# A change to a kernel

A Trainium2 kernel in Tile for eight cores. Each change is traced through the code before it is run; then its result is given, and at the end why.

## The inputs

From the reference program:

~~~python
D_MODEL = 1024
BATCH = 1
SEQ = 1024
DEPTH = 1
RET_HEADS = 4
RET_DK = 128
RET_DV = 256
RET_CHUNK = 128
GLA_HEADS = 4
GLA_DK = 128
GLA_DV = 256
GLA_RANK = 16
GLA_TAU = 16.0
GLA_LOG_GATE_MIN = -1.0
GLA_CHUNK = 64
SWA_Q_HEADS = 16
SWA_KV_HEADS = 4
SWA_HEAD_DIM = 64
SWA_WINDOW = 128
N_BRANCH = 3
BRANCH_WIDTH = RET_HEADS * RET_DV
D_FF = -(-8 * D_MODEL // (3 * 256)) * 256
NORM_EPS = 1e-6
GN_EPS = 1e-5
IN_SPLITS = (
    RET_HEADS * RET_DK, RET_HEADS * RET_DK, RET_HEADS * RET_DV, RET_HEADS * RET_DV,
    GLA_HEADS * GLA_DK, GLA_HEADS * GLA_DK, GLA_HEADS * GLA_DV, GLA_HEADS * GLA_DV, GLA_RANK,
    SWA_Q_HEADS * SWA_HEAD_DIM, SWA_KV_HEADS * SWA_HEAD_DIM, SWA_KV_HEADS * SWA_HEAD_DIM,
    N_BRANCH * D_MODEL,
)
D_IN = sum(IN_SPLITS)
kernel_name = "hybrid_retnet_gla_swa_gated_block"
_drawn_inputs = setup_float32
def setup_float32(seed: int = 0) -> dict:
    key = jax.random.key(0)
    ks = jax.random.split(key, 17)
    f32 = jnp.float32
    def nrm(k, shape, scale):
        return jax.random.normal(k, shape, f32) * scale
    def gain(k, n):
        return 1.0 + nrm(k, (DEPTH, n), 0.05)
    return {
        'x': nrm(ks[0], (BATCH, SEQ, D_MODEL), 1.0),
        'norm_mix_pre': gain(ks[1], D_MODEL),
        'norm_mix_post': gain(ks[2], D_MODEL),
        'w_in': nrm(ks[3], (DEPTH, D_MODEL, D_IN), D_MODEL ** -0.5),
        'ret_norm_w': gain(ks[4], RET_HEADS * RET_DV),
        'ret_norm_b': nrm(ks[5], (DEPTH, RET_HEADS * RET_DV), 0.02),
        'gla_w_alpha2': nrm(ks[6], (DEPTH, GLA_RANK, GLA_HEADS * GLA_DK), GLA_RANK ** -0.5),
        'gla_b_alpha': nrm(ks[7], (DEPTH, GLA_HEADS * GLA_DK), 0.1),
        'gla_norm_w': gain(ks[8], GLA_HEADS * GLA_DV),
        'attn_sinks': nrm(ks[9], (DEPTH, SWA_Q_HEADS), 0.5),
        'w_branch': nrm(ks[10], (DEPTH, N_BRANCH, BRANCH_WIDTH, D_MODEL), BRANCH_WIDTH ** -0.5),
        'w_out': nrm(ks[11], (DEPTH, D_MODEL, D_MODEL), D_MODEL ** -0.5),
        'norm_ffn_pre': gain(ks[12], D_MODEL),
        'norm_ffn_post': gain(ks[13], D_MODEL),
        'ffn_w_gate': nrm(ks[14], (DEPTH, D_MODEL, D_FF), D_MODEL ** -0.5),
        'ffn_w_up': nrm(ks[15], (DEPTH, D_MODEL, D_FF), D_MODEL ** -0.5),
        'ffn_w_down': nrm(ks[16], (DEPTH, D_FF, D_MODEL), D_FF ** -0.5),
    }
def setup_float32(seed=0):
    import zlib
    import numpy as np
    out = dict(_drawn_inputs(seed))
    spreads = {}
    factors = {'ret_norm_b': 4.897, 'attn_sinks': 3.247}
    for name, (base, spread) in spreads.items():
        noise = np.random.default_rng([zlib.crc32(name.encode()), seed]).standard_normal(out[name].shape)
        drawn = base * np.exp(spread * noise) if base else spread * noise
        out[name] = __import__('jax').numpy.asarray(drawn.astype(out[name].dtype))
    for name, factor in factors.items():
        out[name] = (out[name] * factor).astype(out[name].dtype)
    return out
def setup_inputs():
    return {k: jnp.asarray(v).astype(jnp.bfloat16) for k, v in setup_float32(0).items()}
~~~

## The kernel

This version passes the check below. Parts that the changes do not touch are left out, as marked.

~~~python
# ... lines 1 to 6 stand in the diff
U8 = mybir.dt.int8
ACT = mybir.ActivationFunctionType
ALU = mybir.AluOpType
AX = mybir.AxisListType
S = 1024
D = 1024
NT = 8
KD = 8
DFF = 2816
NF = DFF // 128
NEG = -1.0e30
GROUP = [list(range(8))]
# ... lines 19 to 24 left out
OFF = {}
def _lay(start, items):
    for name, kb in items:
        OFF[name] = int(start)
# ... lines 29 to 35 stand in the diff
_lay(OFF["wbr1"], [("za", 4), ("zm", 4), ("bcum", 4), ("junka", 2), ("junkv", 2)])
_e = _lay(Z1, [("hT", 16), ("wqk", 4), ("wvg", 8), ("wsq", 2), ("wskv", 3.25), ("wgt", 6), ("setup", 0.5)])
assert _e <= Z2
_e = _lay(Z2, [("vt", 4), ("ga_t", 4), ("gb_t", 4), ("sdec", 4), ("edec", 4), ("einv", 4),
               ("L", 8), ("P", 8), ("smask", 2), ("bias", 2), ("AT", 2), ("cmask", 0.5),
               ("sqz", 4), ("svz", 4), ("gaT", 2), ("qdT", 2), ("kiT", 2), ("skT", 2),
# ... lines 42 to 45 left out
_lay(OFF["edec"], [("msgl", 4)])
_lay(OFF["wout"], [("PT", 4)])
_lay(OFF["smask"], [("kit", 2)])
_lay(OFF["gaT"], [("y", 2)])
# ... lines 50 to 59 stand in the diff
    return {
        "ret_norm_w": (None, head),
        "ret_norm_b": (None, head),
        "gla_norm_w": (None, head),
# ... lines 64 to 67 left out
def kernel(tc, ins, outs):
    nc = tc.nc
    out = outs[0]
    pid_sp = nc.sync.partition_id()
    pid_dve = nc.vector.partition_id()
    x = ins["x"][0]
# ... lines 74 to 77 left out
    ):
        small = [SMALL0]
        seen = {}
        def kt(shape, dt, name, bufs=1):
            free = math.prod(shape[1:]) * mybir.dt.size(dt)
            off = OFF.get(name, seen.get(name))
            if off is None:
                off = seen[name] = small[0]
                small[0] += -(-free // 32) * 32 * bufs
                assert small[0] <= SMALL1, (name, small[0])
            return keep.tile(shape, dt, name=name, tag=name, bufs=bufs, offset=off)
        def bank(shape, dt=F32, name="mm", tag="mm", bufs=8):
            return psp.tile(shape, dt, name=name, tag=tag, bufs=bufs)
        wbr = [None, None, None]
        ident = kt([128, 128], BF16, "ident")
        mhalf = kt([128, 8], F32, "mhalf")
        msgg = kt([128, 8, 3, 128], BF16, "msgg")
        msgs = kt([128, 8, 128], BF16, "msgs")
# ... lines 96 to 105 stand in the diff
            tc.manual_schedule(engines={ET.PE, ET.Activation, ET.DVE, ET.Pool, ET.SP}),
            tc.collective(
                replica_groups=GROUP, shared_outs=[rcvg[:], rcvs[:], rcvl[:]], sems=3
# ... lines 109 to 120 stand in the diff
            nc.sync.dma_start(
                out=wskv[:, :, 128:192], in_=w_in[:, :, bass.ds(C_SK + 256 + kv_off, 64)]
            )
            alpha2 = kt([16, 128], BF16, "alpha2")
            nc.sync.dma_start(out=alpha2[:], in_=ins["gla_w_alpha2"][0])
            balpha = kt([128, 1], BF16, "balpha")
            nc.sync.dma_start(out=balpha[:], in_=ins["gla_b_alpha"].rearrange("o p -> p o"))
            lnw = kt([128, 3, 256], BF16, "lnw")
            for i, nm in enumerate(("ret_norm_w", "ret_norm_b", "gla_norm_w")):
                nc.sync.dma_start(out=lnw[:, i, :], in_=ins[nm][0:1, :].to_broadcast([128, 256]))
            sink = kt([128, 2], BF16, "sink")
            nc.sync.dma_start(out=sink[:], in_=ins["attn_sinks"][0:1, :].to_broadcast([128, 2]))
            wsq = kt([128, KD, 128], BF16, "wsq")
            nc.sync.dma_start(out=wsq[:], in_=w_in[:, :, bass.ds(C_SQ + pid_sp * 128, 128)])
# ... lines 135 to 147 left out
            wgt = kt([128, KD, 3, 128], BF16, "wgt")
            nc.sync.dma_start(
                out=wgt[:].rearrange("p k n c -> p k (n c)"),
                in_=w_in[:, :, bass.ds(C_GATE + pid_sp * 384, 384)],
            )
            ones_f = kt([128, 128], BF16, "setup")
            nc.gpsimd.memset(ones_f[:], 1.0)
            nc.gpsimd.memset(mhalf[:], -0.5)
            nc.gpsimd.affine_select(
# ... lines 157 to 166 stand in the diff
            svz = kt([128, 2, NT, 128], BF16, "svz")
            nc.vector.memset(svz[:], 0.0)
            hT = kt([128, KD, S], BF16, "hT")
            ssx = kt([128, NT], F32, "ssx")
# ... lines 171 to 177 stand in the diff
                    jk = kt([128, D], BF16, "junkv")
                    nc.vector.scalar_tensor_tensor(
                        out=jk[:], in0=xs, scalar=1.0, in1=xs, op0=ALU.mult, op1=ALU.mult,
                        accum_out=ssx[:, t : t + 1],
                    )
                nc.gpsimd.tensor_scalar(
                    rsx[:, t : t + 1], ssx[:, t : t + 1], 1.0 / D, 1e-6, ALU.mult, ALU.add
                )
                nc.gpsimd.tensor_tensor(
                    rsx[:, t : t + 1], rsx[:, t : t + 1], mhalf[:, 0:1], ALU.pow
# ... lines 188 to 190 left out
            def flip(half, k):
                ps = bank([128, 512], BF16)
                for j in range(4):
                    nc.tensor.transpose(
                        ps[:, j * 128 : (j + 1) * 128],
# ... lines 196 to 202 stand in the diff
            def proj(lhs_of_k, half, m=128):
                ps = bank([m, 512])
                for k in range(KD):
                    nc.tensor.matmul(
                        ps[:], lhsT=lhs_of_k(k), rhs=hT[:, k, half * 512 : (half + 1) * 512],
                        start=(k == 0), stop=(k == KD - 1),
                    )
                return slice(half * 512, (half + 1) * 512), ps
            gat = kt([128, NT, 16], BF16, "gat")
            def svga(half):
                ps = bank([128, 4, 80])
                for j in range(4):
                    t = half * 4 + j
                    for k in range(KD):
                        nc.tensor.matmul(
                            ps[:, j, :], lhsT=hT[:, k, t * 128 : (t + 1) * 128],
                            rhs=wskv[:, k, 128:208], start=(k == 0), stop=(k == KD - 1),
                        )
                ts = slice(half * 4, half * 4 + 4)
                nc.vector.tensor_copy(gat[:, ts, :], ps[:, :, 64:80])
                nc.scalar.copy(svz[:, 0, ts, 0:64], ps[:, :, 0:64])
                nc.scalar.copy(svz[:, 1, ts, 64:128], ps[:, :, 0:64])
            warm = bank([128, 512])
            for _ in range(13):
                nc.tensor.matmul(warm[:], lhsT=ident[:], rhs=svz[:, 0, 0:4, :], start=True, stop=True)
            for t in range(4):
# ... lines 229 to 267 stand in the diff
            nc.gpsimd.tensor_scalar_mul(hsel[:], cst[:, 0:2], 0.5)
            nc.gpsimd.tensor_copy(wskv[:, :, 64:128], wskv[:, :, 0:64])
            dist_i = kt([128, 256], I32, "dist_i")
# ... lines 271 to 273 left out
            bias = kt([128, 2, 256], F32, "bias")
            for a in range(2):
                nc.gpsimd.tensor_scalar_mul(bias[:, a, :], dist[:], cst[:, 4 + a : 5 + a])
            nc.gpsimd.affine_select(
                out=bias[:], in_=bias[:], pattern=[[0, 2], [-1, 256]],
# ... lines 279 to 298 left out
            AT = kt([128, NT, 128], BF16, "AT")
# ... lines 300 to 308 left out
            def sq_proj(half):
                sl, ps = proj(lambda k: wsq[:, k, :], half)
                nc.scalar.mul(sqz[0:64, 0, sl], ps[0:64, :], 0.125)
                nc.scalar.mul(sqz[64:128, 1, sl], ps[64:128, :], 0.125)
            def sk_proj(half):
                sl, ps = proj(lambda k: wskv[:, k, 0:128], half)
                nc.vector.tensor_copy(skT[:, sl], ps[:])
            sq_proj(0)
            svga(1)
            gaT = kt([16, S], BF16, "gaT")
            pst = bank([16, S], BF16)
            for t in range(NT):
                nc.tensor.transpose(pst[:, t * 128 : (t + 1) * 128], gat[:, t, :], ident[:])
            nc.vector.tensor_copy(gaT[:], pst[:])
            sq_proj(1)
            za = kt([128, S], F32, "za")
            zm = kt([128, S], F32, "zm")
            for half in range(2):
# ... lines 327 to 334 stand in the diff
            sk_proj(1)
            nc.vector.scalar_tensor_tensor(
                out=w_eff[:], in0=lnw[:, 2, :], scalar=hsel[:, 1:2], in1=w_tmp[:],
                op0=ALU.mult, op1=ALU.add,
            )
            vt = kt([128, NT, 256], BF16, "vt")
            ga_t = kt([128, NT, 256], BF16, "ga_t")
            gb_t = kt([128, NT, 256], BF16, "gb_t")
            def vg_proj(t):
                ps = bank([128, 2, 256])
                for k in range(KD):
                    nc.tensor.matmul(
                        ps[:].rearrange("p a c -> p (a c)"),
                        lhsT=hT[:, k, t * 128 : (t + 1) * 128],
                        rhs=wvg[:, k, :, :].rearrange("p a c -> p (a c)"),
                        start=(k == 0), stop=(k == KD - 1),
                    )
                return ps
            def vg_out(t, ps):
                nc.scalar.copy(vt[:, t, :], ps[:, 0, :])
                th = kt([128, 256], BF16, "th", bufs=2)
                nc.scalar.activation(th[:], ps[:, 1, :], ACT.Tanh, scale=0.5)
                gs = kt([128, 256], BF16, "gs", bufs=2)
                nc.vector.scalar_tensor_tensor(
                    out=gs[:], in0=th[:], scalar=1.0, in1=ps[:, 1, :],
                    op0=ALU.add, op1=ALU.mult,
                )
                nc.gpsimd.tensor_mul(ga_t[:, t, :], gs[:], w_eff[:])
                nc.gpsimd.tensor_mul(gb_t[:, t, :], gs[:], b_eff[:])
            class Window:
                def __init__(self, g):
                    self.g = g
                def scores(self):
# ... lines 368 to 373 left out
                    for j in range(4):
# ... lines 375 to 383 left out
                        for a in range(2):
                            i = 2 * j + a
                            nc.vector.tensor_tensor_reduce(
                                out=self.L[:, i, k0:], in0=ps[:, a, k0:], in1=bias[:, a, k0:],
                                scale=1.0, scalar=sink_f[:, a : a + 1], op0=ALU.add, op1=ALU.max,
                                accum_out=self.mx[:, i : i + 1],
# ... lines 390 to 396 left out
                def exps(self, lo, hi):
                    for i in range(lo, hi):
                        k0 = 0 if self.g * 4 + i // 2 > 0 else 128
                        nc.scalar.activation(
                            self.P[:, i, k0:], self.L[:, i, k0:], ACT.Exp,
                            bias=self.nm[:, i : i + 1], accum_out=self.sm[:, i : i + 1],
# ... lines 403 to 405 left out
                def norm(self):
                    nc.vector.tensor_add(self.sm[:], self.sm[:], self.es[:])
                    nc.vector.reciprocal(self.sm[:], self.sm[:])
                    for i in range(8):
                        k0 = 0 if self.g * 4 + i // 2 > 0 else 128
                        nc.vector.tensor_scalar_mul(
                            self.P[:, i, k0:], self.P[:, i, k0:], self.sm[:, i : i + 1]
                        )
                def flip(self):
                    g = self.g
                    self.PT = kt([128, 8, 2, 128], BF16, "PT")
                    for j2 in range(2):
                        pt = bank([128, 4, 2, 128], BF16)
                        for i2 in range(4):
                            i = j2 * 4 + i2
                            for kb in range(2):
                                if g * 4 + i // 2 > 0 or kb == 1:
                                    nc.tensor.transpose(
                                        pt[:, i2, kb, :], self.P[:, i, kb * 128 : (kb + 1) * 128],
                                        ident[:],
                                    )
                        if g == 0 and j2 == 0:
                            nc.scalar.copy(self.PT[:, 0:2, 1, :], pt[:, 0:2, 1, :])
                            nc.scalar.copy(self.PT[:, 2:4, :, :], pt[:, 2:4, :, :])
                        else:
                            nc.scalar.copy(self.PT[:, j2 * 4 : j2 * 4 + 4, :, :], pt[:])
                def values(self):
                    g = self.g
                    po = bank([128, 4, 128])
                    for j in range(4):
                        n = g * 4 + j
                        idx = [(a, kb) for a in range(2) for kb in range(2) if n > 0 or kb == 1]
                        for m, (a, kb) in enumerate(idx):
# ... lines 439 to 442 left out
                            )
                    nc.scalar.copy(msgs[:, g * 4 : (g + 1) * 4, :], po[:])
            w0, w1 = Window(0), Window(1)
# ... lines 446 to 453 stand in the diff
                out=bflat, data0=smask[:].rearrange("p n c -> p (n c)"),
                data1=zm[:], initial=0.0, op0=ALU.mult, op1=ALU.add,
            )
            mid = kt([128, NT], F32, "mid")
            nc.vector.tensor_copy(mid[:], bcum[:, :, 63])
            nc.vector.tensor_sub(
                bcum[:], bcum[:], mid[:].unsqueeze(2).to_broadcast([128, NT, 128])
# ... lines 461 to 463 left out
            w0.exps(0, 4)
            vg_out(0, v0)
            v1 = vg_proj(1)
# ... lines 467 to 484 stand in the diff
                sl, ps = proj(lambda k: wqk[:, k, 1, :], half)
                nc.vector.tensor_mul(kiT[:, sl], ps[:], einv[:, sl])
            def q_proj(half):
                sl, ps = proj(lambda k: wqk[:, k, 0, :], half)
                nc.vector.scalar_tensor_tensor(
                    out=qdT[:, sl], in0=ps[:], scalar=128.0 ** -0.5, in1=edec[:, sl],
                    op0=ALU.mult, op1=ALU.mult,
                )
            k_proj(0)
            w0.values()
            k_proj(1)
            w1.exps(0, 4)
# ... lines 497 to 503 stand in the diff
            st6 = kt([128, NT, 6], F32, "st6")
            mv = kt([128, NT, 2], F32, "mv")
            rs = kt([128, NT], F32, "rs")
            nmr = kt([128, NT], F32, "nmr")
            lin = {"st": None}
            def flip_k():
                pst = bank([128, NT, 128], BF16)
                for c in range(NT):
                    nc.tensor.transpose(pst[:, c, :], kiT[:, c * 128 : (c + 1) * 128], ident[:])
                nc.vector.tensor_copy(kit[:], pst[:])
            def intra(g):
                ps = bank([128, 4, 128])
                for j in range(4):
                    sl = slice((g * 4 + j) * 128, (g * 4 + j + 1) * 128)
                    nc.tensor.matmul(
                        ps[:, j, :], lhsT=kiT[:, sl], rhs=qdT[:, sl], start=True, stop=True
                    )
                nc.vector.copy_predicated(AT[:, g * 4 : (g + 1) * 4, :], cmask[:], ps[:])
            def state(c):
                ps = bank([128, 256])
                nc.tensor.matmul(ps[:], lhsT=kit[:, c, :], rhs=vt[:, c, :], start=True, stop=True)
                st = kt([128, 256], F32, "st", bufs=2)
                if c == 0:
                    nc.vector.tensor_copy(st[:], ps[:])
                else:
                    nc.vector.scalar_tensor_tensor(
                        out=st[:], in0=lin["st"][:], scalar=fs[:, c - 1 : c], in1=ps[:],
                        op0=ALU.mult, op1=ALU.add,
# ... lines 532 to 549 stand in the diff
                nc.vector.scalar_tensor_tensor(
                    out=m2[:], in0=mv[:, cs, 0], scalar=sel_gla, in1=mv[:, cs, 0],
                    op0=ALU.mult, op1=ALU.mult,
                )
                nc.vector.scalar_tensor_tensor(
                    out=m2[:], in0=m2[:], scalar=eps_h, in1=mv[:, cs, 1],
                    op0=ALU.add, op1=ALU.add,
                )
                nc.gpsimd.tensor_tensor(rs[:, cs], m2[:], mhalf[:, 0:2], ALU.pow)
            def head_out(g):
                cs = slice(2 * g, 2 * g + 2)
                nc.vector.scalar_tensor_tensor(
                    out=nmr[:, cs], in0=mv[:, cs, 0], scalar=nsel_ret[:], in1=rs[:, cs],
                    op0=ALU.mult, op1=ALU.mult,
                )
                lin["y", g] = []
                for j in range(2):
                    c = 2 * g + j
                    y = kt([128, 256], BF16, "y", bufs=4)
                    nc.scalar.activation(
                        y[:], lin[g][:, j, :], ACT.Identity,
                        bias=nmr[:, c : c + 1], scale=rs[:, c : c + 1],
                    )
                    nc.vector.tensor_mul(y[:], y[:], ga_t[:, c, :])
                    nc.vector.tensor_add(y[:], y[:], gb_t[:, c, :])
                    lin["y", g].append(y)
            def head_flip(g):
                tp = bank([128, 2, 2, 128], BF16)
# ... lines 578 to 583 left out
            def gates(n, half):
                _, ps = proj(lambda k: wgt[:, k, n, :], half)
                nc.scalar.activation(
                    msgg[:, half * 4 : (half + 1) * 4, n, :],
                    ps[:].rearrange("p (a c) -> p a c", a=4), ACT.Tanh, scale=0.5,
                )
            FG = [(0, 4), (4, 4), (8, 4), (12, 4), (16, 4), (20, 2)]
            wg, wu, wd = {}, {}, {}
            vg = ins["ffn_w_gate"][0].rearrange("(k p) f -> p k f", p=128)
            vu = ins["ffn_w_up"][0].rearrange("(k p) f -> p k f", p=128)
            vd = ins["ffn_w_down"][0].rearrange("(f p) d -> p f d", p=128)
            def load_ffn(i):
                f0, nf = FG[i]
                for d, v_, a in ((wg, vg, "g"), (wu, vu, "u")):
                    d[i] = kt([128, KD, nf * 128], BF16, f"w{a}{i}")
                    yield nc.sync.dma_start(out=d[i][:], in_=v_[:, :, f0 * 128 : (f0 + nf) * 128])
            def load_down(i):
                f0, nf = FG[i]
                wd[i] = kt([128, nf, D], BF16, f"wd{i}")
# ... lines 603 to 617 stand in the diff
            wout = kt([128, KD, D], BF16, "wout")
            nc.sync.dma_start(
                out=wout[:], in_=ins["w_out"][0].rearrange("(k p) d -> p k d", p=128)
# ... lines 621 to 661 stand in the diff
            gates(1, 1)
            head_flip(3)
            incl = cc.remote_dma_broadcast_einops(
                rcvl[:], msgl[:], remote_sem=cc.sems[2], rearrange="R p S b t -> S p R b t"
            )
            incg = cc.remote_dma_broadcast_einops(
                rcvg[:].rearrange("p (r n) t -> p r n t", n=3), msgg[:],
                remote_sem=cc.sems[0], rearrange="R p S n t -> S p R n t",
# ... lines 670 to 673 left out
            tc.add_manual_dep(
                late[0].ins, sent.name,
                mybir.DependencyInfo(mybir.DependencyClass.Sync, mybir.DependencyReason.DATA),
                reason="bulk loads behind the messages",
            )
# ... lines 679 to 794 stand in the diff
~~~

## The check

Each version is built for the chip and then run in the instruction-level simulator with its race detector on. The run must end, and the outputs must be finite and agree with the reference within bounds. A version can fail by a data race, a semaphore race, a deadlock, NaN or inf, wrong values, a read of memory that it has not written, or a refusal by the build. The simulator fills memory that was never written with NaN and refuses most reads of bytes that still belong to an earlier tile. Tile gives a tile its slot at its first write; tiles of one tag take their slots in the order in which the code first writes them, while other ready work may be reordered; a deadlock over slots is found when the kernel is built. The race detector takes semaphore waits and drains, with what follows from them, as order. Queue order serves between TensorE's matmuls and transposes, except in the row-tile case below; on another engine it does not order a compute instruction's write after an earlier compute instruction's read, whatever the distance. It also counts as data races, when nothing orders them, two engines on one PSUM bank and 32-partition quadrant, reads included; two matmuls from different row tiles of one tiling mode into one bank and quadrant; and two Pool instructions in which different Q7 cores both read or both write the same 16 partitions, the cores being counted from each operand's start partition. A wait on an engine's compute instruction covers its earlier compute instructions. Most reads of SBUF or PSUM bytes last written under another tensor's name are refused, padding included.

## Change 1, to the kernel above

~~~diff
--- before.py
+++ after.py
@@ -1,6 +1,7 @@
 import math
 import concourse.bass as bass
 from concourse import mybir
+from concourse.replica_groups import get_cc_xor_peer_info
 F32 = mybir.dt.float32
 BF16 = mybir.dt.bfloat16
 I32 = mybir.dt.int32
@@ -29,7 +30,7 @@
         start += kb * KB
     return int(start)
 _e = _lay(0, [("wbr0", 16), ("wbr2", 16), ("wbr1", 16), ("wout", 16), ("rcvg", 6), ("rcvs", 2),
-              ("rcvl", 4), ("fin", 2), ("xo", 2), ("wpost_b", 2), ("wpre2_b", 2), ("wpost2_b", 2),
+              ("rcvl", 4), ("fin0", 1), ("fin1", 1), ("xo", 2), ("wpost_b", 2), ("wpre2T", 0.03125), ("junk2", 1), ("wpost2_b", 2),
               ("ident", 0.25), ("mhalf", 0.03125), ("eps4", 0.03125), ("eps1", 0.03125)])
 assert _e <= Z1
 _lay(OFF["wout"], [(f"x{i}", 2) for i in range(8)])
@@ -50,10 +51,10 @@
 _lay(OFF["lnw"], [("st", 2)])
 _e = _lay(Z1, [(f"w{a}{i}", 8 if i < 5 else 4) for i in range(6) for a in "gu"])
 assert _e <= ZT
-OFF["every"] = OFF["wg0"]
+_lay(OFF["wg0"], [("every0", 7), ("every1", 7)])
 _lay(0, [(f"wd{i}", 8) for i in range(6)])
 _e = _lay(ZT, [("mT", 2), ("ms", 4), ("mm2", 4), ("yw", 4), ("x1f", 4), ("x1w", 2), ("h2T", 2),
-               ("hid", 5.5), ("sg", 2), ("dg", 0.25), ("n1", 0.0625), ("n2", 0.0625), ("n3", 0.0625)])
+               ("hid", 5.5), ("sg", 2), ("n1", 0.0625), ("n2", 0.0625), ("n3", 0.0625)])
 assert _e <= TOP, _e
 def input_shard_spec():
     head = ("core_b", "hbm")
@@ -96,10 +97,9 @@
         rcvg = kt([128, 24, 128], BF16, "rcvg")
         rcvs = kt([128, 8, 128], BF16, "rcvs")
         rcvl = kt([128, 8, 2, 128], BF16, "rcvl")
-        fin = kt([128, D], BF16, "fin")
         xo = kt([128, D], BF16, "xo")
         wpost_b = kt([128, D], BF16, "wpost_b")
-        wpre2_b = kt([128, D], BF16, "wpre2_b")
+        wpre2T = kt([128, KD], BF16, "wpre2T")
         wpost2_b = kt([128, D], BF16, "wpost2_b")
         ET = mybir.EngineType
         with (
@@ -109,12 +109,13 @@
             ) as cc,
         ):
             xt = [kt([128, D], BF16, f"x{i}") for i in range(NT)]
+            wpre = kt([128, KD], BF16, "wpre")
             for i in range(NT):
                 nc.sync.dma_start(out=xt[i][:], in_=x[i * 128 : (i + 1) * 128, :])
-            wpre = kt([128, KD], BF16, "wpre")
-            nc.sync.dma_start(
-                out=wpre[:], in_=ins["norm_mix_pre"][0].rearrange("(k p) -> p k", p=128)
-            )
+                if i == 3:
+                    nc.sync.dma_start(
+                        out=wpre[:], in_=ins["norm_mix_pre"][0].rearrange("(k p) -> p k", p=128)
+                    )
             wskv = kt([128, KD, 208], BF16, "wskv")
             kv_off = (pid_sp // 2) * 64
             nc.sync.dma_start(out=wskv[:, :, 192:208], in_=w_in[:, :, C_GA : C_GA + 16])
@@ -157,10 +158,6 @@
                 out=ident[:], in_=ones_f[:], pattern=[[-1, 128]],
                 compare_op=ALU.is_equal, fill=0.0, base=0, channel_multiplier=1,
             )
-            wpre_f = kt([128, KD], F32, "wpre_f")
-            balpha_f = kt([128, 1], F32, "balpha_f")
-            nc.gpsimd.tensor_copy(wpre_f[:], wpre[:])
-            nc.gpsimd.tensor_copy(balpha_f[:], balpha[:])
             smask = kt([128, NT, 128], BF16, "smask")
             nc.vector.memset(smask[:], 1.0)
             nc.vector.memset(smask[:, :, 0:1], 0.0)
@@ -171,7 +168,7 @@
             rsx = kt([128, NT], F32, "rsx")
             def square(t):
                 xs = xt[t][:]
-                if t in (0, 2, 4, 5, 7):
+                if t not in (1, 3):
                     jk = kt([128, D], BF16, "junka")
                     nc.scalar.activation(jk[:], xs, ACT.Square, accum_out=ssx[:, t : t + 1])
                 else:
@@ -196,7 +193,7 @@
                         xt[half * 4 + j][:, k * 128 : (k + 1) * 128], ident[:],
                     )
                 dst = hT[:, k, half * 512 : (half + 1) * 512]
-                if k in ((1, 4, 7), (1, 4, 7))[half]:
+                if k in ((6, 7), (1, 4, 7))[half]:
                     nc.scalar.activation(dst, ps[:], ACT.Copy, scale=wpre_f[:, k : k + 1])
                 else:
                     nc.vector.tensor_scalar_mul(dst, ps[:], wpre_f[:, k : k + 1])
@@ -229,39 +226,45 @@
                 square(t)
             for t in range(4):
                 scale_x(t)
+            wpre_f = kt([128, KD], F32, "wpre_f")
+            nc.vector.tensor_copy(wpre_f[:], wpre[:])
             for t in range(4, 8):
                 square(t)
-            for k in range(4):
+            for k in range(3):
                 flip(0, k)
             scale_x(4)
-            for k in range(4, 8):
+            for k in range(3, 6):
                 flip(0, k)
             for t in range(5, 8):
                 scale_x(t)
+            for k in range(6, 8):
+                flip(0, k)
             svga(0)
             for k in range(KD):
                 flip(1, k)
             sqz = kt([128, 2, S], BF16, "sqz")
             nc.gpsimd.memset(sqz[:], 0.0)
-            tab = kt([128, 6, 8], F32, "tab")
+            tab = kt([128, 7, 8], F32, "tab")
             nc.gpsimd.memset(tab[:], 0.0)
             nc.gpsimd.memset(tab[:, 0, 0:4], 1.0)
             nc.gpsimd.memset(tab[:, 1, 4:8], 1.0)
             nc.gpsimd.memset(tab[:, 3, 0:4], 1e-5)
+            nc.gpsimd.memset(tab[:, 6, 0:4], 1e30)
             nc.gpsimd.memset(tab[:, 3, 4:8], 1e-6)
             for h in range(4):
-                nc.gpsimd.memset(tab[:, 2, h : h + 1], math.log1p(-(2.0 ** (-5 - h))))
+                nc.gpsimd.memset(tab[:, 2, h : h + 1], 16.0 * math.log1p(-(2.0 ** (-5 - h))))
             for q in range(16):
                 nc.gpsimd.memset(
                     tab[:, 4 + q % 2, q // 2 : q // 2 + 1], -(2.0 ** (-8.0 * (q + 1) / 16))
                 )
-            cst = kt([128, 6], F32, "cst")
+            cst = kt([128, 7], F32, "cst")
             nc.vector.tensor_copy(
                 cst[:], tab[:, :, bass.ds(pid_dve, 1)].rearrange("p a o -> p (a o)")
             )
-            sel_ret, sel_gla, logg, eps_h = (cst[:, i : i + 1] for i in range(4))
-            selg16 = kt([128, 1], F32, "selg16")
-            nc.gpsimd.tensor_scalar_mul(selg16[:], sel_gla, 1.0 / 16.0)
+            sel_ret, sel_gla, zcap, eps_h = (cst[:, i : i + 1] for i in range(4))
+            zoff = kt([128, 1], F32, "zoff")
+            nc.gpsimd.tensor_copy(zoff[:], balpha[:])
+            nc.gpsimd.tensor_add(zoff[:], zoff[:], cst[:, 6:7])
             nsel_ret = kt([128, 1], F32, "nsel_ret")
             nc.gpsimd.tensor_scalar_mul(nsel_ret[:], sel_ret, -1.0)
             hsel = kt([128, 2], F32, "hsel")
@@ -327,8 +330,8 @@
                 ps = bank([128, 512])
                 sl = slice(half * 512, (half + 1) * 512)
                 nc.tensor.matmul(ps[:], lhsT=alpha2[:], rhs=gaT[:, sl], start=True, stop=True)
-                nc.scalar.activation(za[:, sl], ps[:], ACT.Abs, bias=balpha_f[:])
-                nc.vector.tensor_scalar(zm[:, sl], ps[:], balpha_f[:], 0.0, ALU.add, ALU.min)
+                nc.scalar.activation(za[:, sl], ps[:], ACT.Abs, bias=zoff[:])
+                nc.vector.tensor_scalar(zm[:, sl], ps[:], zoff[:], zcap, ALU.add, ALU.min)
             sk_proj(0)
             nc.scalar.activation(za[:], za[:], ACT.Exp, scale=-1.0)
             nc.scalar.activation(za[:], za[:], ACT.Ln, bias=1.0)
@@ -446,8 +449,7 @@
             w0.scores()
             v0 = vg_proj(0)
             nc.vector.tensor_sub(zm[:], zm[:], za[:])
-            nc.vector.tensor_scalar(zm[:], zm[:], selg16[:], -1.0, ALU.mult, ALU.max)
-            nc.vector.tensor_scalar_add(zm[:], zm[:], logg)
+            nc.vector.tensor_scalar(zm[:], zm[:], 1.0 / 16.0, -1.0, ALU.mult, ALU.max)
             bcum = kt([128, NT, 128], F32, "bcum")
             bflat = bcum[:].rearrange("p n c -> p (n c)")
             nc.vector.tensor_tensor_scan(
@@ -467,18 +469,19 @@
             w0.exps(4, 8)
             vg_out(1, v1)
             v2 = vg_proj(2)
+            vg_out(2, v2)
             edec = kt([128, S], F32, "edec")
             einv = kt([128, S], F32, "einv")
             nc.scalar.activation(einv[:], bflat, ACT.Exp, scale=-1.0)
             w0.norm()
-            vg_out(2, v2)
             v3 = vg_proj(3)
+            vg_out(3, v3)
+            v4 = vg_proj(4)
             nc.scalar.activation(edec[:], bflat, ACT.Exp)
             nc.scalar.activation(fs[:, 0:7], fs[:, 0:7], ACT.Exp)
             w1.scores()
-            vg_out(3, v3)
-            v4 = vg_proj(4)
             w0.flip()
+            vg_out(4, v4)
             kiT = kt([128, S], BF16, "kiT")
             qdT = kt([128, S], BF16, "qdT")
             def k_proj(half):
@@ -497,7 +500,6 @@
             q_proj(0)
             w1.exps(4, 8)
             q_proj(1)
-            w1.norm()
             kit = kt([128, NT, 128], BF16, "kit")
             sdec = kt([128, NT, 256], BF16, "sdec")
             msgl = kt([128, 8, 2, 128], BF16, "msgl")
@@ -532,18 +534,26 @@
                     )
                 lin["st"] = st
                 nc.scalar.activation(sdec[:, c + 1, :], st[:], ACT.Copy, scale=fs[:, c : c + 1])
-            def out_mm(c):
-                if c % 2 == 0:
-                    lin[c // 2] = bank([128, 2, 256])
-                ps = lin[c // 2][:, c % 2, :]
-                nc.tensor.matmul(ps, lhsT=AT[:, c, :], rhs=vt[:, c, :], start=True, stop=(c == 0))
-                if c > 0:
+            def out_mm(g):
+                lin[g] = bank([128, 2, 256])
+                for j in range(2):
+                    c = 2 * g + j
+                    ps = lin[g][:, j, :]
                     nc.tensor.matmul(
-                        ps, lhsT=qdT[:, c * 128 : (c + 1) * 128], rhs=sdec[:, c, :],
-                        start=False, stop=True,
-                    )
-                nc.vector.bn_stats(st6[:, c, :], ps)
-                nc.vector.bn_aggr(mv[:, c, :], st6[:, c, :])
+                        ps, lhsT=AT[:, c, :], rhs=vt[:, c, :], start=True, stop=(c == 0)
+                    )
+                    if c > 0:
+                        nc.tensor.matmul(
+                            ps, lhsT=qdT[:, c * 128 : (c + 1) * 128], rhs=sdec[:, c, :],
+                            start=False, stop=True,
+                        )
+                for j in range(2):
+                    c = 2 * g + j
+                    nc.vector.bn_stats(st6[:, c, :], lin[g][:, j, :])
+                for j in range(2):
+                    c = 2 * g + j
+                    nc.vector.bn_aggr(mv[:, c, :], st6[:, c, :])
+                head_stats(g)
             def head_stats(g):
                 cs = slice(2 * g, 2 * g + 2)
                 m2 = kt([128, 2], F32, "m2", bufs=2)
@@ -603,15 +613,14 @@
                 return nc.sync.dma_start(out=wd[i][:], in_=vd[:, f0 : f0 + nf, :])
             load_branch(1)
             flip_k()
+            w1.norm()
             intra(0)
-            vg_out(4, v4)
             v = vg_proj(5)
             state(0)
             w1.flip()
             vg_out(5, v)
             v = vg_proj(6)
             state(1)
-            out_mm(0)
             intra(1)
             w1.values()
             vg_out(6, v)
@@ -621,41 +630,37 @@
             )
             v = vg_proj(7)
             state(2)
-            out_mm(1)
-            head_stats(0)
+            out_mm(0)
             vg_out(7, v)
             incs = cc.remote_dma_broadcast_einops(
                 rcvs[:], msgs[:], remote_sem=cc.sems[1], rearrange="R p S t -> S p R t"
             )
             nc.sync.dma_start(out=xo[:], in_=x[bass.ds(pid_sp * 128, 128), :])
             for tl, nm in (
-                (wpost_b, "norm_mix_post"), (wpre2_b, "norm_ffn_pre"), (wpost2_b, "norm_ffn_post"),
+                (wpost_b, "norm_mix_post"), (wpost2_b, "norm_ffn_post"),
             ):
                 nc.sync.dma_start(out=tl[:], in_=ins[nm][0:1, :].to_broadcast([128, D]))
+            nc.sync.dma_start(
+                out=wpre2T[:], in_=ins["norm_ffn_pre"][0].rearrange("(k p) -> p k", p=128)
+            )
             list(load_ffn(4))
             list(load_ffn(1))
             gates(2, 0)
             state(3)
-            out_mm(2)
             head_out(0)
+            gates(2, 1)
+            out_mm(1)
             state(4)
-            gates(2, 1)
-            out_mm(3)
-            head_stats(1)
             head_flip(0)
             state(5)
-            out_mm(4)
             gates(0, 0)
+            out_mm(2)
+            head_out(1)
             state(6)
-            out_mm(5)
-            head_out(1)
-            head_stats(2)
+            gates(0, 1)
+            out_mm(3)
             head_flip(1)
-            gates(0, 1)
-            out_mm(6)
-            out_mm(7)
             head_out(2)
-            head_stats(3)
             gates(1, 0)
             head_flip(2)
             head_out(3)
@@ -679,116 +684,175 @@
             cc.wait_inc(cc.sems[1], incs, acquire=[rcvs[:]])
             cc.wait_inc(cc.sems[2], incl, acquire=[rcvl[:]])
             cc.wait_inc(cc.sems[0], incg, acquire=[rcvg[:]])
-        mT = kt([128, KD, 128], BF16, "mT")
-        ms = kt([128, KD, 128], F32, "ms")
-        for n in (2, 0, 1):
-            for half in range(2):
-                ps = bank([128, 4, 128])
-                hs = slice(half * 4, half * 4 + 4)
-                for j in range(4):
-                    db = half * 4 + j
-                    for k in range(KD):
-                        rhs = rcvs[:, k, :] if n == 2 else rcvl[:, n * 4 + k // 2, k % 2, :]
+        with tc.manual_schedule(engines={ET.PE, ET.Activation, ET.DVE, ET.Pool}):
+            mT = kt([128, KD, 128], BF16, "mT")
+            ms = kt([128, KD, 128], F32, "ms")
+            for n in (2, 0, 1):
+                for half in range(2):
+                    ps = bank([128, 4, 128])
+                    hs = slice(half * 4, half * 4 + 4)
+                    for j in range(4):
+                        db = half * 4 + j
+                        for k in range(KD):
+                            rhs = rcvs[:, k, :] if n == 2 else rcvl[:, n * 4 + k // 2, k % 2, :]
+                            nc.tensor.matmul(
+                                ps[:, j, :], lhsT=wbr[n][:, k, db * 128 : (db + 1) * 128], rhs=rhs,
+                                start=(k == 0), stop=(k == KD - 1),
+                            )
+                    gate = rcvg[:, n * 8 + half * 4 : n * 8 + half * 4 + 4, :]
+                    if n == 2:
+                        nc.vector.scalar_tensor_tensor(
+                            out=ms[:, hs, :], in0=gate, scalar=1.0, in1=ps[:],
+                            op0=ALU.add, op1=ALU.mult,
+                        )
+                    else:
+                        mm2 = kt([128, 4, 128], F32, "mm2", bufs=2)
+                        nc.vector.scalar_tensor_tensor(
+                            out=mm2[:], in0=gate, scalar=1.0, in1=ps[:], op0=ALU.add, op1=ALU.mult
+                        )
+                        dst = ms if n == 0 else mT
+                        nc.vector.tensor_add(dst[:, hs, :], ms[:, hs, :], mm2[:])
+            def rstd(halves, eps, name):
+                r = kt([128, 4], F32, name)
+                for h, src in enumerate(halves):
+                    jk = kt([128, 512], BF16, "sg", bufs=2)
+                    nc.scalar.activation(jk[:], src, ACT.Square, accum_out=r[:, h : h + 1])
+                nc.gpsimd.tensor_scalar(r[:, 2:3], r[:, 0:1], 1.0 / D, eps, ALU.mult, ALU.add)
+                nc.gpsimd.tensor_scalar(r[:, 3:4], r[:, 1:2], 1.0 / D, r[:, 2:3], ALU.mult, ALU.add)
+                nc.gpsimd.tensor_tensor(r[:, 3:4], r[:, 3:4], mhalf[:, 0:1], ALU.pow)
+                return r[:, 3:4]
+            x1 = kt([128, 2, 512], F32, "x1f")
+            r1t = kt([128, 4], F32, "n1")
+            nsum = kt([128, 16], F32, "n2")
+            for h in range(2):
+                jk = kt([128, 512], BF16, "sg", bufs=2)
+                nc.scalar.activation(
+                    jk[:], xo[:, h * 512 : (h + 1) * 512], ACT.Square, scale=D ** -0.5,
+                    accum_out=nsum[:, h : h + 1],
+                )
+            nc.gpsimd.tensor_add(nsum[:, 2:3], nsum[:, 0:1], nsum[:, 1:2])
+            yps = [bank([128, 512]) for _ in range(2)]
+            for kh in range(2):
+                for h in range(2):
+                    for k in range(kh * 4, kh * 4 + 4):
                         nc.tensor.matmul(
-                            ps[:, j, :], lhsT=wbr[n][:, k, db * 128 : (db + 1) * 128], rhs=rhs,
+                            yps[h][:], lhsT=mT[:, k, :], rhs=wout[:, k, h * 512 : (h + 1) * 512],
                             start=(k == 0), stop=(k == KD - 1),
                         )
-                gate = rcvg[:, n * 8 + half * 4 : n * 8 + half * 4 + 4, :]
-                if n == 2:
-                    nc.vector.scalar_tensor_tensor(
-                        out=ms[:, hs, :], in0=gate, scalar=1.0, in1=ps[:],
-                        op0=ALU.add, op1=ALU.mult,
-                    )
-                else:
-                    mm2 = kt([128, 4, 128], F32, "mm2", bufs=2)
-                    nc.vector.scalar_tensor_tensor(
-                        out=mm2[:], in0=gate, scalar=1.0, in1=ps[:], op0=ALU.add, op1=ALU.mult
-                    )
-                    dst = ms if n == 0 else mT
-                    nc.vector.tensor_add(dst[:, hs, :], ms[:, hs, :], mm2[:])
-        def rstd(halves, eps, name):
-            r = kt([128, 4], F32, name)
-            for h, src in enumerate(halves):
+            warm = bank([128, 512])
+            for i in range(15):
+                nc.tensor.matmul(
+                    warm[:], lhsT=mT[:, i % 8, :], rhs=wout[:, i % 8, 0:512], start=True, stop=True
+                )
+            yw = []
+            for h in range(2):
+                hs = slice(h * 512, (h + 1) * 512)
                 jk = kt([128, 512], BF16, "sg", bufs=2)
-                nc.scalar.activation(jk[:], src, ACT.Square, accum_out=r[:, h : h + 1])
-            nc.gpsimd.tensor_scalar(r[:, 2:3], r[:, 0:1], 1.0 / D, eps, ALU.mult, ALU.add)
-            nc.gpsimd.tensor_scalar(r[:, 3:4], r[:, 1:2], 1.0 / D, r[:, 2:3], ALU.mult, ALU.add)
-            nc.gpsimd.tensor_tensor(r[:, 3:4], r[:, 3:4], mhalf[:, 0:1], ALU.pow)
-            return r[:, 3:4]
-        x1 = kt([128, 2, 512], F32, "x1f")
-        x1w = kt([128, D], BF16, "x1w")
-        yps = [bank([128, 512]) for _ in range(2)]
-        for kh in range(2):
+                nc.scalar.activation(jk[:], yps[h][:], ACT.Square, accum_out=r1t[:, h : h + 1])
+                yw.append(kt([128, 512], F32, "yw", bufs=2))
+                nc.vector.tensor_mul(yw[h][:], yps[h][:], wpost_b[:, hs])
+                jk = kt([128, 512], BF16, "junk2")
+                nc.vector.scalar_tensor_tensor(
+                    out=jk[:], in0=yw[h][:], scalar=2.0 / D, in1=xo[:, hs], op0=ALU.mult,
+                    op1=ALU.mult, accum_out=nsum[:, 3 + h : 4 + h],
+                )
             for h in range(2):
-                for k in range(kh * 4, kh * 4 + 4):
+                jk = kt([128, 512], BF16, "sg", bufs=2)
+                nc.scalar.activation(
+                    jk[:], yw[h][:], ACT.Square, scale=D ** -0.5, accum_out=nsum[:, 5 + h : 6 + h]
+                )
+            nc.gpsimd.tensor_scalar(r1t[:, 2:3], r1t[:, 0:1], 1.0 / D, 4e-6, ALU.mult, ALU.add)
+            nc.gpsimd.tensor_scalar(
+                r1t[:, 3:4], r1t[:, 1:2], 1.0 / D, r1t[:, 2:3], ALU.mult, ALU.add
+            )
+            r1 = r1t[:, 3:4]
+            nc.gpsimd.tensor_tensor(r1, r1, mhalf[:, 0:1], ALU.pow)
+            nc.vector.tensor_add(nsum[:, 7:9], nsum[:, 3:7:2], nsum[:, 4:7:2])
+            nc.vector.tensor_scalar(
+                nsum[:, 9:10], nsum[:, 8:9], r1, nsum[:, 7:8], ALU.mult, ALU.add
+            )
+            nc.vector.tensor_scalar(
+                nsum[:, 10:11], nsum[:, 9:10], r1, nsum[:, 2:3], ALU.mult, ALU.add
+            )
+            nc.vector.tensor_scalar(nsum[:, 11:12], nsum[:, 10:11], 0.0, 1e-6, ALU.max, ALU.add)
+            r2 = nsum[:, 12:13]
+            nc.gpsimd.tensor_tensor(r2, nsum[:, 11:12], mhalf[:, 0:1], ALU.pow)
+            x1s = kt([128, 2, 512], BF16, "x1w")
+            for h in range(2):
+                hs = slice(h * 512, (h + 1) * 512)
+                nc.vector.scalar_tensor_tensor(
+                    out=x1[:, h, :], in0=yw[h][:], scalar=r1, in1=xo[:, hs], op0=ALU.mult, op1=ALU.add
+                )
+            nc.vector.tensor_scalar_mul(x1s[:, 0, :], x1[:, 0, :], r2)
+            nc.scalar.activation(x1s[:, 1, :], x1[:, 1, :], ACT.Copy, scale=r2)
+            h2T = kt([128, KD, 128], BF16, "h2T")
+            for h in range(2):
+                tp = bank([128, 4, 128], BF16)
+                for j in range(4):
+                    nc.tensor.transpose(tp[:, j, :], x1s[:, h, j * 128 : (j + 1) * 128], ident[:])
+                hs = slice(h * 4, h * 4 + 4)
+                nc.vector.tensor_mul(
+                    h2T[:, hs, :], tp[:], wpre2T[:, hs].unsqueeze(2).to_broadcast([128, 4, 128])
+                )
+            hid = kt([128, NF, 128], BF16, "hid")
+            for i in (4, 1, 0, 2, 3, 5):
+                f0, nf = FG[i]
+                pg = bank([128, 4, 128])
+                pu = bank([128, 4, 128])
+                for w, ps in ((wg[i], pg), (wu[i], pu)):
+                    for j in range(nf):
+                        for k in range(KD):
+                            nc.tensor.matmul(
+                                ps[:, j, :], lhsT=w[:, k, j * 128 : (j + 1) * 128],
+                                rhs=h2T[:, k, :], start=(k == 0), stop=(k == KD - 1),
+                            )
+                sg = kt([128, 512], BF16, "sg", bufs=2)
+                sgv = sg[:].rearrange("p (j t) -> p j t", j=4)
+                nc.scalar.activation(sgv[:, 0:nf, :], pg[:, 0:nf, :], ACT.Silu)
+                nc.vector.tensor_mul(hid[:, f0 : f0 + nf, :], sgv[:, 0:nf, :], pu[:, 0:nf, :])
+            fps = [bank([128, 512]) for _ in range(2)]
+            last = NF - 4
+            for f, h in [(f, h) for f in range(last) for h in range(2)] + [
+                (f, h) for h in range(2) for f in range(last, NF)
+            ]:
+                if True:
                     nc.tensor.matmul(
-                        yps[h][:], lhsT=mT[:, k, :], rhs=wout[:, k, h * 512 : (h + 1) * 512],
-                        start=(k == 0), stop=(k == KD - 1),
-                    )
-        r1 = rstd([p[:] for p in yps], 4e-6, "n1")
-        for h in range(2):
-            hs = slice(h * 512, (h + 1) * 512)
-            yw = kt([128, 512], F32, "yw", bufs=2)
-            nc.vector.tensor_mul(yw[:], yps[h][:], wpost_b[:, hs])
-            nc.vector.scalar_tensor_tensor(
-                out=x1[:, h, :], in0=yw[:], scalar=r1, in1=xo[:, hs], op0=ALU.mult, op1=ALU.add
-            )
-        r2 = rstd([x1[:, h, :] for h in range(2)], 1e-6, "n2")
-        for h in range(2):
-            hs = slice(h * 512, (h + 1) * 512)
-            nc.vector.tensor_mul(x1w[:, hs], x1[:, h, :], wpre2_b[:, hs])
-        for h in range(2):
-            hs = slice(h * 512, (h + 1) * 512)
-            nc.vector.tensor_scalar_mul(x1w[:, hs], x1w[:, hs], r2)
-        h2T = kt([128, KD, 128], BF16, "h2T")
-        for h in range(2):
-            tp = bank([128, 4, 128], BF16)
-            for j in range(4):
-                k = h * 4 + j
-                nc.tensor.transpose(tp[:, j, :], x1w[:, k * 128 : (k + 1) * 128], ident[:])
-            if h == 0:
-                nc.scalar.copy(h2T[:, 0:4, :], tp[:])
-            else:
-                nc.vector.tensor_copy(h2T[:, 4:8, :], tp[:])
-        hid = kt([128, NF, 128], BF16, "hid")
-        for i in (4, 1, 0, 2, 3, 5):
-            f0, nf = FG[i]
-            pg = bank([128, 4, 128])
-            pu = bank([128, 4, 128])
-            for w, ps in ((wg[i], pg), (wu[i], pu)):
-                for j in range(nf):
-                    for k in range(KD):
-                        nc.tensor.matmul(
-                            ps[:, j, :], lhsT=w[:, k, j * 128 : (j + 1) * 128],
-                            rhs=h2T[:, k, :], start=(k == 0), stop=(k == KD - 1),
-                        )
-            sg = kt([128, 512], BF16, "sg", bufs=2)
-            sgv = sg[:].rearrange("p (j t) -> p j t", j=4)
-            nc.scalar.activation(sgv[:, 0:nf, :], pg[:, 0:nf, :], ACT.Silu)
-            nc.vector.tensor_mul(hid[:, f0 : f0 + nf, :], sgv[:, 0:nf, :], pu[:, 0:nf, :])
-        fps = [bank([128, 512]) for _ in range(2)]
-        last = NF - 4
-        for f, h in [(f, h) for f in range(last) for h in range(2)] + [
-            (f, h) for h in range(2) for f in range(last, NF)
-        ]:
-            if True:
-                nc.tensor.matmul(
-                    fps[h][:], lhsT=hid[:, f, :], rhs=wd[f // 4][:, f % 4, h * 512 : (h + 1) * 512],
-                    start=(f == 0), stop=(f == NF - 1),
-                )
-        every = kt([128, 8, D], BF16, "every")
-        with tc.collective(replica_groups=GROUP, shared_outs=[every[:]], sems=1) as cc:
+                        fps[h][:], lhsT=hid[:, f, :], rhs=wd[f // 4][:, f % 4, h * 512 : (h + 1) * 512],
+                        start=(f == 0), stop=(f == NF - 1),
+                    )
+        fin = [kt([128, 512], BF16, f"fin{h}") for h in range(2)]
+        every = [kt([128, 7, 512], BF16, f"every{h}") for h in range(2)]
+        with tc.collective(
+            replica_groups=GROUP, shared_outs=[e[:] for e in every], sems=2
+        ) as cc:
             r3 = rstd([p[:] for p in fps], 1e-6, "n3")
             for h in range(2):
                 hs = slice(h * 512, (h + 1) * 512)
                 fw = kt([128, 512], F32, "yw", bufs=2)
                 nc.vector.tensor_mul(fw[:], fps[h][:], wpost2_b[:, hs])
                 nc.vector.scalar_tensor_tensor(
-                    out=fin[:, hs], in0=fw[:], scalar=r3, in1=x1[:, h, :],
+                    out=fin[h][:], in0=fw[:], scalar=r3, in1=x1[:, h, :],
                     op0=ALU.mult, op1=ALU.add,
                 )
-            inc = cc.remote_dma_broadcast_einops(
-                every[:], fin[:], remote_sem=cc.sems[0], repeat="R p d -> S p R d"
-            )
-            cc.wait_inc(cc.sems[0], inc, acquire=[every[:]])
-            nc.sync.dma_start(out=out[0].rearrange("(r p) d -> p r d", p=128), in_=every[:])
+            for arm in tc.SwitchCoreId([ET.Pool]):
+                rank = arm.logical % 8
+                if rank == 0:
+                    cc.wait_entry_barrier(synchronizes=[])
+                    for h in range(2):
+                        cc.wait_inc(cc.sems[h], 80, acquire=[every[h][:]])
+                else:
+                    peer = get_cc_xor_peer_info(arm.logical, rank, node_id_4=arm.node_id_4)
+                    for h in range(2):
+                        cc.remote_dma(
+                            every[h][:, rank - 1, :], fin[h][:], remote_sem=cc.sems[h],
+                            pid=peer.peer_pid, routing_id=peer.peer_routing_id,
+                            dma_engine_mask=peer.peer_dma_mask,
+                        )
+            with tc.If(pid_sp == 0):
+                for h in range(2):
+                    hs = slice(h * 512, (h + 1) * 512)
+                    nc.sync.dma_start(out=out[0][0:128, hs], in_=fin[h][:])
+                    nc.sync.dma_start(
+                        out=out[0][128:1024, hs].rearrange("(r p) d -> p r d", p=128),
+                        in_=every[h][:],
+                    )
~~~

### Trace

1. The hunks, in order.
   - Import of `get_cc_xor_peer_info`.
   - Layout: `fin` becomes `fin0`/`fin1`; `wpre2_b` becomes `wpre2T` and `junk2`; `every` becomes `every0`/`every1` over `wg0`; `dg` is dropped.
   - Tiles `fin` and `wpre2_b` are replaced, and the `wpre` load moves behind x3.
   - `balpha_f` goes; `wpre_f` moves to DVE; squares and flips are split differently between engines.
   - `tab`/`cst` grow to 7 rows; `zoff` and `zcap` replace `selg16` and `logg`.
   - The gate arithmetic on `za`/`zm` changes.
   - `vg_out` and `w1.norm` move.
   - `out_mm` takes a pair g and calls `head_stats`; the tail order of states, gates and heads changes.
   - The second part goes under `manual_schedule`, with `nsum`, `junk2`, 15 warm matmuls and a fused second norm.
   - The final broadcast becomes a gather to rank 0 with `sems=2`, threshold 80, and an output under `tc.If(pid_sp == 0)`.

2. Layout. `fin0` and `fin1` are [128,512] BF16, 1024 bytes each, as laid. `wpre2T` is 16 bytes in 32. `junk2` is 1024 in 1024. The region shrinks from 2048 to 1056 bytes there. `every0` and `every1` are 7·512·2 = 7168 bytes each, 14 KiB against the 16 KiB of `wg0` and its neighbour `wu0`. `n2` is 64 bytes and `nsum` [128,16] F32 is exactly 64. In the small area `tab` rises from 192 to 224 bytes, `cst` stays in 32, `zoff` takes the place of `selg16`, and `balpha_f` is gone, so the total is level.

3. First norm. Is `wpre_f` written before `flip` reads it? `nc.vector.tensor_copy(wpre_f[:], wpre[:])` precedes `flip(0, 0)`; the function looks the name up only when called. The `wpre` DMA precedes it under the same name. `flip(0, k)` needs x0 to x3 scaled, done by `for t in range(4): scale_x(t)`. `flip(1, k)` needs x4 to x7, scaled before. `svga(0)` reads all eight k of half 0, and `flip(0, 6)` and `flip(0, 7)` now stand just before it.

4. Gate arithmetic. On cores 4 to 7, `zcap` = 0 and `cst` column 6 = 0, so `zm` = min(z+b, 0), then minus ln(1+exp(-|z+b|)), times 1/16, max -1: the old formula. On cores 0 to 3, `zoff` is about 1e30, so min gives `zcap` = 16·log g. Does 1e30 overflow in `za`? Abs gives 1e30, finite in fp32; Exp of -1e30 is 0; Ln(0+1) is 0. The result is log g, at lowest about -0.032, above the -1 clamp. No inf appears. Both pointer scalars `zoff` and `zcap` are F32, so they share a dtype as the Trainium skill's VectorE page requires. `zoff` is written on Pool after the DVE write of `cst`, all from partition 0, each Q7 core on its own partitions.

5. PSUM slots of the moved calls, eight in the ring. `v4` is allocated, then `w1.scores` appears to use one bank for each of its four j (the allocation is left out), then `w0.flip` two; `vg_out(4, v4)` releases it at distance 6. `lin[0]`: `gates(2,0)` and `state(3)` follow, then `head_out(0)`. `lin[1]`: `state(4)`, `head_flip(0)`, `state(5)`, `gates(0,0)`, `lin[2]`, then `head_out(1)`: five newer banks. `lin[2]`: `state(6)`, `gates(0,1)`, `lin[3]`, `head_flip(1)`, then `head_out(2)`. `lin[3]`: `head_flip(1)`, `gates(1,0)`, `head_flip(2)`, then `head_out(3)`. No ninth allocation precedes a release in code order.

6. `out_mm(g)` inputs. `sdec[c+1]` comes from `state(c)`. g=0 needs `sdec[1]`: `state(0)` ran. g=1 needs 2 and 3: `state(2)` ran. g=2 needs 4 and 5: `state(4)` ran. g=3 needs 6 and 7: `state(6)` ran. AT and vt are complete for each c. Can the second `start=True` in the bank spoil the first chunk? The AT matmul and the `qdT` matmul of c=2g finish their group before c=2g+1 starts; the clear touches bits, not data, as the Trainium skill's PSUM page says. `bn_stats` follows both groups, and `head_stats(g)` follows both `bn_aggr`.

7. `w1.norm()` is after `w1.exps(4, 8)`, whose `sm` it reads, and before `w1.flip()`, which reads `P`. No read of the unnormalised P is printed between.

8. Second norm. `nsum[:, 7:9]` adds columns 3,5 to 4,6: column 7 is (2/D)·sum(yw·xo), column 8 is the mean of yw². Column 10 is (c8·r1 + c7)·r1 + mean(xo²), which is the mean square of x1. Every column read is written: 0 and 1 by Activation, 2 by Pool, 3 and 4 by DVE, 5 and 6 by Activation, 7 to 11 by DVE, 12 by Pool. The two `yw` tiles live together in two slots; `fw` comes only after `x1` is made. `junk2` and `sg` reuse follows code order, with Tile's releases between.

9. `h2T`: block h·4+j of x1s transposed has feature k·128+p on partition p, and `wpre2T` is loaded as "(k p) -> p k", so the gain matches. `tp` is the only PSUM input of that DVE instruction, and a BF16 read is legal. Square on Activation and the multiply on DVE both read `yps[h]`, one tile; Tile's same-bank serialisation separates them. Warm matmuls write a bank no one reads, from `mT` and `wout` already written.

10. Gather. Rank r sends to `arm.logical ^ r`, core 0 of the group, into `every[h][:, r - 1, :]`, r-1 from 0 to 6: seven distinct slots. Rows 128 to 1023 read `every` in rank order, rows 0 to 127 read core 0's own `fin`. `fin[h]` is written by DVE before the Pool arm reads it. Half h signals `sems[h]`, so the halves do not fill each other's count.

11. Is 80 right for seven senders? Seven full counts of 16 would be 112, and 80 would then pass early and make a race. Each send carries `dma_engine_mask=peer.peer_dma_mask`, so the increment may depend on the mask; 3·16 + 4·8 = 80 is one uneven split that fits. The printed lines do not define the masks or the increment. This stays the open point; it supports neither finding.

12. Entry and exit. Rank 0 calls `cc.wait_entry_barrier(synchronizes=[])`; no such call is printed in the senders' arms, so their order behind core 0's last reads of `wg0` rests on `remote_dma` inside the collective. The printed lines do not contradict it. Output is now written by core 0 alone, where all cores wrote it before; the check's reading of `out` is not printed. On core 0 the SP reads of `every` follow the Pool `acquire`.

13. Weighing. Layout, gate algebra and norm algebra all close on printed lines; the slots close if `w1.scores` takes four banks, whose allocation is left out. The riskiest new access is the remote write into `every[h]` on core 0 against its read by SP; `cc.wait_inc(cc.sems[h], 80, acquire=[every[h][:]])` closes it if 80 is the masked total. No certain fault was found, so a pass is forecast, with a semaphore count too low or too high as the leading alternative.

Verdict before the run: it passes the check (chance of passing: 69 in 100).

### Result

The version passed the check.

## Why change 1 passed

A near version read memory that it had not written, or went out of bounds:

~~~text
concourse.bass_interp.WorkerFailure: Worker process crashed during simulation: 2 (exit code 1), 4 (exit code 1), 6 (exit code 1), 7 (exit code 1), 8 (exit code 1)
Worker 2 raised RuntimeError: Attempt to read data for sbuf tensor every0_1909 (id: 189) accessed memory that's potentially conflicting with
- wg0_1145 (line 89, id: 145)
(The other workers' errors are in this exception's `raised`, and on stderr.)
~~~

From that version to this one:

~~~diff
--- before.py
+++ after.py
@@ -849,8 +849,10 @@
                             dma_engine_mask=peer.peer_dma_mask,
                         )
-            for h in range(2):
-                hs = slice(h * 512, (h + 1) * 512)
-                nc.sync.dma_start(out=out[0][0:128, hs], in_=fin[h][:])
-                nc.sync.dma_start(
-                    out=out[0][128:1024, hs].rearrange("(r p) d -> p r d", p=128), in_=every[h][:]
-                )
+            with tc.If(pid_sp == 0):
+                for h in range(2):
+                    hs = slice(h * 512, (h + 1) * 512)
+                    nc.sync.dma_start(out=out[0][0:128, hs], in_=fin[h][:])
+                    nc.sync.dma_start(
+                        out=out[0][128:1024, hs].rearrange("(r p) d -> p r d", p=128),
+                        in_=every[h][:],
+                    )
~~~

The easiest place to break is the final read of `every`. Only core 0 receives anything there: its arm is `rank == 0`, and the seven other arms only send. On those cores the bytes at `every0` were last written as `wg0`, at whose start `_lay(OFF["wg0"], [("every0", 7), ("every1", 7)])` places it. `every0` is 7168 bytes, wholly inside the 8192 of `wg0`.

The near version issued the two output DMAs per half without a branch, so every core read its `every`. The message names that pair: `every0_1909` "potentially conflicting with" `wg0_1145`. The check's rule decides the case: most reads of bytes last written under another tensor's name are refused, and the message shows that this one is. No wait could help, because a read after the join waits for the largest announced count while the join pads the other arms up to it; padding raises the count and writes no data.

`with tc.If(pid_sp == 0):` keeps both the `fin` and `every` stores on the receiving core. There the read itself waits, through `cc.wait_inc(cc.sems[h], 80, acquire=[every[h][:]])`. The seven slots `rank - 1`, 0 to 6, fill all of `every[h]`, and core 0's own rows come from `fin[h]`. The simulator pass says nothing of a chip; this was not run there.

The trace in hindsight. The forecast was right. Step 12 came nearest the deciding point: "Output is now written by core 0 alone, where all cores wrote it before". It did not say that the other seven cores hold no `every` data, and step 13 ranked only core 0's own read as the riskiest.

Step 12 is false in "the SP reads of `every` follow the Pool `acquire`": `wait_inc` by default executes nothing on Pool, and the SP reads themselves wait for 80.

Step 11 guessed the split 3·16 + 4·8; the pass shows that 80 satisfies the checker, not how it divides. Step 10's "`arm.logical ^ r`" was inferred from the helper's name. Step 5 took four banks for `w1.scores` from lines left out. Step 12's doubt over the senders' entry order closes for the simulator only.

To carry over. When a broadcast to all cores becomes a gather to one, check that every later read of the receive buffer runs only on the core that receives, above all where that buffer lies over another tensor's bytes.
